# A change to a kernel

A Trainium2 kernel in raw Bass. Each change is traced through the code before it is run; then its result is given, and at the end why.

## The inputs

From the reference program:

~~~python
D_MODEL = 1024
BATCH = 1
SEQ = 512
DEPTH = 1
HEAD_DIM = 64
NSA_HEADS = 8
NSA_KV_HEADS = 2
NSA_GROUP = NSA_HEADS // NSA_KV_HEADS
CMP_BLOCK = 32
CMP_STRIDE = 16
CMP_HIDDEN = 256
SLC_BLOCK = 64
N_SELECT = 16
WINDOW = 512
NSA_Q_BLOCK = 64
N_BRANCH = 3
CONV_CHANNELS = 256
CONV_WIDTH = 31
GLA_HEADS = 4
GLA_KEY_DIM = 128
GLA_VALUE_DIM = 256
GLA_GATE_RANK = 16
GLA_TAU = 16.0
GLA_CHUNK = 64
REL_BUCKETS = 32
REL_MAX_DIST = 128
D_FF = -(-8 * D_MODEL // (3 * 256)) * 256
PLE_DIM = 256
EPS = 1e-6
NEG = -1e30
BIG = 1e30
D_MIX = NSA_HEADS * HEAD_DIM + CONV_CHANNELS + GLA_VALUE_DIM
IN_SPLITS = (
    NSA_HEADS * HEAD_DIM,
    NSA_KV_HEADS * HEAD_DIM, NSA_KV_HEADS * HEAD_DIM,
    NSA_KV_HEADS * HEAD_DIM, NSA_KV_HEADS * HEAD_DIM,
    NSA_KV_HEADS * HEAD_DIM, NSA_KV_HEADS * HEAD_DIM,
    NSA_HEADS * N_BRANCH,
    2 * CONV_CHANNELS,
    GLA_KEY_DIM, GLA_KEY_DIM, GLA_VALUE_DIM,
    GLA_GATE_RANK,
    GLA_VALUE_DIM,
)
D_IN = sum(IN_SPLITS)
def setup_inputs(seed=0):
    out = dict(first_inputs(seed))
    for name, value in second_inputs(seed + 1).items():
        if name != "x":
            out[name + "_2"] = value
    return out
def setup_inputs(seed=0):
    import zlib
    import numpy as np
    out = dict(_drawn_inputs(seed))
    spreads = {}
    factors = {'cmp_pos_k': 24.436,
     'cmp_b1_k': 64.0,
     'cmp_pos_v': 3.146,
     'cmp_b1_v': 8.0,
     'conv_b': 5.1,
     'conv_ln_g': 3.04,
     'conv_ln_b': 8.0,
     'gla_b_alpha': 8.0,
     'gla_norm_g': 3.86,
     'ple_norm_g': 6.85,
     'ctx_2': 3.646,
     'c_ctx_2': 5.158,
     'norm1_g_2': 3.135,
     'norm2_g_2': 15.519,
     'decay_w2_2': 46.031,
     'iclr_a2_2': 7.875,
     'k_k_2': 200.0,
     'k_a_2': 5.39,
     'gn_g_2': 64.0,
     'gn_b_2': 200.0,
     'fourier_g_2': 40.168,
     'ffn_conv_b_2': 38.456}
    for name, (base, spread) in spreads.items():
        noise = np.random.default_rng([zlib.crc32(name.encode()), seed]).standard_normal(out[name].shape)
        drawn = base * np.exp(spread * noise) if base else spread * noise
        out[name] = jnp.asarray(drawn.astype(out[name].dtype))
    for name, factor in factors.items():
        out[name] = (out[name] * factor).astype(out[name].dtype)
    return out
~~~

## The kernel

This version passes the check below. Parts that the changes do not touch are left out, as marked.

~~~python
import math
from contextlib import ExitStack, contextmanager
import numpy as np
import concourse.bass as bass
from concourse import mybir
F32 = mybir.dt.float32
ALU = mybir.AluOpType
ACT = mybir.ActivationFunctionType
AX = mybir.AxisListType
P = 128
D = 1024
KT = D // P
S = 512
CTX = 256
T2 = CTX + S
EPS = 1e-6
NEG = -1e30
NPAIR = 4
QT = S // P
NCMP = S // 16 - 1
CONV_W = 31
FT = 2816 // P
# ... lines 23 to 29 stand in the diff
    UNIT0[_n] = NUNITS
    NUNITS += _c
NUNITS_PAD = -(-NUNITS // 4) * 4
COLS = [("mix_g", 8), ("ffn_g", 8), ("ple_g", 8), ("fin_g", 8), ("b1k", 2), ("b1v", 2),
        ("posk", 16), ("posv", 16), ("conv_b", 2), ("ln_g", 2), ("ln_b", 2), ("conv_w", 2 * CONV_W),
        ("gla_b", 1), ("gla_g", 2), ("n1_g", 8), ("n2_g", 8), ("fin2_g", 8), ("ada_b", 48),
        ("c", 16), ("rconv", 36), ("w0", 8), ("a0", 8), ("k_k", 4), ("k_a", 4), ("r_k", 4),
        ("gn_g", 4), ("gn_b", 4), ("fc_w", 44 * 9), ("fc_b", 44), ("fo_g", 4)]
COL0, NCOLS = {}, 0
for _n, _c in COLS:
    COL0[_n] = NCOLS
# ... lines 41 to 44 left out
        self.eng, self.sem, self.total, self.index, self.per = eng, sem, 0, None, 0
# ... lines 46 to 48 left out
    def wait(self, engine=None):
# ... lines 50 to 66 left out
    def __init__(self, sem, tag, orders, alone=()):
        self.sem_of, self.first, self.given = {}, {}, {}
        for engine, order in orders.items():
# ... lines 70 to 88 left out
def build(nc, A, out, upto=99, dump=None, nunits=NUNITS_PAD):
    with ExitStack() as ctx:
        sem_of = {}
        def sem(name):
            if name not in sem_of:
                sem_of[name] = ctx.enter_context(nc.semaphore(name))
            return sem_of[name]
        SB_COLS = 53000
        mem = ctx.enter_context(nc.sbuf_tensor("mem", [P, SB_COLS], F32))
        psum = ctx.enter_context(nc.psum_tensor("psum", [P, 8, 512], F32))
        ps = [psum[:, b, :] for b in range(8)]
# ... lines 100 to 123 left out
        xT = base.take(KT, S)
        hT = base.take(KT, T2)
# ... lines 126 to 129 left out
        rstd = base.take(512)
# ... lines 131 to 133 left out
        def col(name, i=0, n=1):
            return cols[:, COL0[name] + i:COL0[name] + i + n]
# ... lines 136 to 182 left out
        r_gl = Region(xT.offset, xT.offset + KT * S)
# ... lines 184 to 199 left out
        units = A["units"]
        units_done = sem("units_done")
# ... lines 202 to 207 left out
        def stage(f):
            if len(built) < upto:
                built.append(f)
                stages.append([f()])
            return f
        def joined(f):
            if len(built) < upto:
                built.append(f)
                stages[-1].append(f())
            return f
        def run(eng, key, steps):
            for n, parts in enumerate(stages):
                if n:
                    eng.wait_ge(stage_done, 4 * n)
                for part in parts:
# ... lines 223 to 227 left out
        def load(eng, name, dst, src):
            eng.dma_start(dst, src).then_inc(sem("ld_" + name), 16)
# ... lines 230 to 233 left out
        def per_unit(pe, u0, count, use, body=4):
            def one(j, i):
                slot = (u0 + j) % 4
                pe.wait_ge(landed[slot], 16 * ((u0 + j) // 4 + 1 + i * (body // 4)))
                use(slot, j, i).then_inc(units_done, 1)
# ... lines 239 to 246 left out
        def product(pe, slot, rhs, dst, ready=None):
            for k in range(8):
                if ready:
                    ready(pe, k)
                last = pe.matmul(dst, ring[:, slot, k, :], rhs(k), start=(k == 0), stop=(k == 7))
            return last
        def linear_pe(pe, u0, count, rhs, bank_free, banks=4, ready=None):
            def use(slot, j, i):
                pe.wait_ge(bank_free, 4 * i + j + 1)
                return product(pe, slot, rhs, ps[j % banks], ready)
            per_unit(pe, u0, count, use)
# ... lines 258 to 264 stand in the diff
            norms[1] += KT * (shift is not None)
            pooled = pooled and source is not None
            sums = norms[3] = norms[3] + pooled
            def act(eng, steps):
                if r:
                    eng.wait_ge(summed, r)
                else:
                    eng.wait_ge(sem("eps_set"), 1)
# ... lines 273 to 278 stand in the diff
                eng.wait_ge(summed, r + 1)
                steps.link(eng.activation(rstd2[:, 0:n], ps[7][:, 0:n], ACT.Ln, scale=1.0 / D, bias=eps))
                eng.activation(rstd[:, 0:n], rstd2[:, 0:n], ACT.Exp, scale=-0.5).then_inc(rooted, 1)
                if late_rows:
                    late_rows(eng)
                if shift is not None:
                    for k in range(KT):
                        eng.wait_ge(scaled, KT * r + k + 1)
                        eng.activation(dst(k), dst(k), ACT.Identity, bias=shift(k)).then_inc(shifted, 1)
            def pool(eng, steps):
# ... lines 289 to 291 left out
                eng.sem_inc(added, 1)
            def pe(eng, steps):
                if before_sum:
                    before_sum(eng)
                if pooled:
                    eng.wait_ge(added, sums)
# ... lines 298 to 302 left out
                        eng.wait_ge(squared, KT * r + k + 1)
                        last = eng.matmul(ps[7][:, 0:n], ones, sqr[:, k, 0:n], start=(k == 0), stop=(k == KT - 1))
                last.then_inc(summed, 1)
                if after_sum:
                    after_sum(eng)
            def dve(eng, steps):
                eng.wait_ge(rooted, r + 1)
                for k in range(KT):
                    eng.scalar_tensor_tensor(dst(k), src(k), g(k), rstd[:, 0:n], ALU.mult,
                                             ALU.mult).then_inc(scaled, 1)
# ... lines 313 to 318 stand in the diff
            def ready(eng, k):
                eng.wait_ge(s, n + k + 1)
            return ready
        x_in = [sem(f"x_in{k}") for k in range(KT)]
        first_loads = []
        @stage
        def start():
            def act(eng, steps):
                for k in (1, 3):
                    eng.dma_start(xT[:, k, :], A["xT"][:, k, :]).then_inc(x_in[k], 16)
                load(eng, "consts", mem[:, ident.offset:ident.offset + 3 * P], A["consts"])
                for k in (5, 7):
                    eng.dma_start(xT[:, k, :], A["xT"][:, k, :]).then_inc(x_in[k], 16)
# ... lines 332 to 339 left out
            def sp(eng, steps):
                for k in range(0, KT, 2):
                    eng.dma_start(xT[:, k, :], A["xT"][:, k, :]).then_inc(x_in[k], 16)
# ... lines 343 to 353 left out
            first_loads.append(sp)
            return dict(act=act, pe=pe, dve=dve, pool=pool)
        @joined
        def norm1():
            return norm(lambda k: xT[:, k, :], lambda k: hT[:, k, 0:S], lambda k: col("mix_g", k),
                        source=lambda eng, k: eng.wait_ge(x_in[k], 16), pooled=False)
        UNITS = ["ga", "gq", "gk", "cg0", "cg1", "ca0", "ca1", "kc", "vc", "ks", "kw", "gr0", "gr1", "nq0", "nq1", "nq2", "nq3"]
        SLOTS = UNITS[:9] + ["nat0", "nat1", "nat2", "nat3"] + UNITS[9:]
        fr = Events(sem, "front", {
            "act": (("abs", 1), ("gates", 1), ("logged", 1), ("eq", 1), ("decays", 1), ("ek", 1), ("kept", 1), ("squared", 2),
                    ("copied", 2), ("rooted", 1), ("gla_squared", 2), ("acted", 6), ("gla_rooted", 2)),
            "pe": (("alpha", 1), ("gates_turned", 1), ("biased", 1), ("turned", 1), ("attn", 4), ("nat", 4), ("intra", 1),
                   ("u", 1), ("meaned", 1), ("inter", 1), ("summed", 1), ("hidden", 2), ("gla_summed", 2), ("small", 1)),
            "dve": (("cummed", 1), ("laid", 2), ("bias_put", 1), ("masked", 4), ("convolved", 2), ("stated", 1), ("centred", 2),
                    ("added", 4), ("scaled", 2), ("gla_out", 2), ("small_put", 1)),
        })
        @joined
        def front():
            free, swap, blocked, cleared = sem("in1_free"), sem("cmp_swap"), sem("cmp_blocked"), sem("cmp_cleared")
            u0 = UNIT0["in1"]
# ... lines 374 to 379 left out
            def pe(eng, steps):
# ... lines 381 to 383 left out
                def unit(name):
                    def use(slot, j, i):
                        bank_free(name)
                        return product(eng, slot, lambda k: hT[:, k, 0:S], bank(name), ready)
                    per_unit(eng, u0 + UNITS.index(name), 1, use)
# ... lines 389 to 446 left out
                def conv_sum(src, read, done):
                    eng.wait_ge(*fr(read, 2))
# ... lines 449 to 497 left out
                eng.wait_ge(*fr("added", 4))
# ... lines 499 to 507 left out
            def act(eng, steps):
                def out_of(name):
                    if name.startswith("nat"):
                        eng.wait_ge(*fr("nat", int(name[3]) + 1))
                    else:
                        eng.wait_ge(units_done, u0 + UNITS.index(name) + 1)
                def copied(name, z, scale=1.0):
                    out_of(name)
                    eng.activation(zT[:, z, :], bank(name), ACT.Copy, scale=scale).then_inc(free, 1)
# ... lines 517 to 538 left out
                eng.activation(gl_t[1], gl_cum, ACT.Exp, scale=1.0 / 16).then_inc(fr.of("eq"), 1)
                eng.activation(gl_dn, gl_cum[:, C - 1:S:C], ACT.Exp, scale=1.0 / 16).then_inc(fr.of("decays"), 1)
                eng.activation(gl_t[2], gl_cum, ACT.Exp, scale=-1.0 / 16).then_inc(fr.of("ek"), 1)
# ... lines 542 to 573 left out
                eng.activation(rstd, rstd2, ACT.Exp, scale=-0.5).then_inc(fr.of("rooted"), 1)
                for hp in range(2):
                    eng.wait_ge(*fr("added", 2 * hp + 2))
                    eng.activation(gl_t[hp], gl_o[:, hp, :], ACT.Square).then_inc(fr.of("gla_squared"), 1)
                out_of("gr0")
                eng.activation(gl_silu[:, 0, :], bank("gr0"), ACT.Silu).then_inc(free, 1)
                for m in range(2):
                    eng.wait_ge(*fr("scaled", m + 1))
                    eng.activation(mixT[:, 4 + m, :], cvx[:, m, :], ACT.Silu, bias=col("ln_b", m))
                eng.wait_ge(*fr("hidden", 1))
                for m in range(2):
                    eng.activation(hidk[:, m, :], ps[5][:, 64 * m:64 * m + 2 * NCMP], ACT.Silu,
                                   bias=col("b1k", m)).then_inc(fr.of("acted"), 1)
                out_of("gr1")
                eng.activation(gl_silu[:, 1, :], bank("gr1"), ACT.Silu).then_inc(free, 1)
                eng.wait_ge(*fr("hidden", 2))
                eng.wait_ge(cleared, 1)
                for m in range(2):
                    for g in range(2):
                        eng.activation(hidv[:, m, g, :, 0:NCMP], view(ps[6], 64 * m + g * NCMP, [[0, 4], [1, NCMP]]), ACT.Silu,
                                       bias=col("b1v", m)).then_inc(fr.of("acted"), 1)
# ... lines 595 to 598 left out
                for hp in range(2):
                    eng.activation(gl_t[hp], gl_t[hp], ACT.Exp, scale=-0.5).then_inc(fr.of("gla_rooted"), 1)
                for j in range(NPAIR):
                    copied(f"nq{j}", ZQ + j, scale=0.125)
            def dve(eng, steps):
# ... lines 604 to 627 left out
                def taps():
# ... lines 629 to 634 left out
                    for k in range(CONV_W):
                        for m in range(2):
# ... lines 637 to 640 left out
                            tap = lambda: eng.scalar_tensor_tensor(cva[:, m, :], cvh[:, m, k:k + S], w, cva[:, m, :],
# ... lines 642 to 677 left out
                for hp in range(2):
                    eng.wait_ge(*fr("copied", hp + 1))
                    for par in range(2):
                        o = view(gl_o[:, hp, :], par * C, [[2 * C, QT], [1, C]])
                        eng.tensor_tensor(o, o, ps[5 + par][:, hp * 256:hp * 256 + 256].rearrange(
                            "p (t c) -> p t c", t=QT), ALU.add).then_inc(fr.of("added"), 1)
                eng.wait_ge(*fr("rooted", 1))
                eng.wait_ge(*fr("centred", 2))
                for m in range(2):
                    eng.scalar_tensor_tensor(cvx[:, m, :], cvx[:, m, :], col("ln_g", m), rstd, ALU.mult,
                                             ALU.mult).then_inc(fr.of("scaled"), 1)
# ... lines 689 to 722 left out
        def attention():
# ... lines 724 to 738 left out
            def pe(eng, steps):
# ... lines 740 to 753 left out
                def turn(u):
# ... lines 755 to 758 left out
                    for g in range(2):
                        for kb in range(1 if j is None else i + 1):
                            src = sc_c[:, 4 * g:4 * g + 4].rearrange("p j n -> p (j n)") if j is None else \
# ... lines 762 to 854 left out
            def act(eng, steps):
                def exponential(u):
# ... lines 857 to 859 left out
                    if j is None:
                        for h in range(8):
                            last = eng.activation(sc_c[:, h, 0:n], sc_c[:, h, 0:n], ACT.Exp, scale=-1.0, bias=low_c[:, h:h + 1])
                    else:
                        for g in range(2):
                            a = sc[u % 2][g][:, 0:n]
                            last = eng.activation(a, a, ACT.Exp, scale=-1.0, bias=low[u % 2][:, g:g + 1])
# ... lines 867 to 876 left out
                eng.wait_ge(*fr("gla_out", 2))
                load(eng, "x_again", xT, A["xT"])
                for u in range(NU + 4):
                    if 1 <= u <= NU:
                        keep(u - 1)
                    if u >= 4 and order[u - 4][2] == 1:
                        keep_out(*order[u - 4][:2])
                    if u < NU:
                        exponential(u)
            return dict(pe=pe, dve=dve, act=act, pool=pool)
# ... lines 887 to 893 stand in the diff
            load(eng, "ctxT", ctxT, A["ctxT"])
            eng.activation(cs[:, :, 0:2], view(col("c"), 0, [[1, 8], [8, 2]]), ACT.Silu).then_inc(cond, 1)
            eng.sem_inc(got, 2)
        def ctx_squares(eng):
            arrived(eng, "ctxT")
            for k in range(KT):
                eng.activation(sqc[:, k, :], ctxT[:, k, :], ACT.Square).then_inc(ctx_squared, 1)
        def ctx_sum(eng):
            for k in range(KT):
                eng.wait_ge(ctx_squared, k + 1)
                last = eng.matmul(ps[6][:, 0:CTX], ones, sqc[:, k, :], start=(k == 0), stop=(k == KT - 1))
            last.then_inc(ctx_summed, 1)
        def ada_units(eng, n, count):
            def use(slot, b, q):
                if q == 0 and b < 11:
                    eng.wait_ge(got, b + 1)
                for k in range(2):
                    for c in range(4):
                        last = eng.matmul(ps[ada_bank(b)][32 * c:32 * c + 32, 0:P], cs[:, 2 * q + k, :],
                                          ring[:, slot, 4 * k + c, :], start=(q == 0 and k == 0), stop=(q == 3 and k == 1))
                return last
            for j in range(n, n + count):
                per_unit(eng, ada_unit(j), 1, lambda slot, _, i: use(slot, j // 4, j % 4))
# ... lines 917 to 922 left out
        def ada_row(eng, b):
            eng.wait_ge(units_done, ada_unit(4 * b + 3) + 1)
            eng.copy(modrow[:, b, :], ps[ada_bank(b)][:, 0:P]).then_inc(got, 1)
        def ada_columns(eng, steps, turn, lo, hi, banks, gained):
            eng.wait_ge(turned_, turn)
            for n, at in enumerate(range(lo, hi, 16)):
                to = min(at + 16, hi)
                steps.did(eng.tensor_tensor(mod[:, at:to, :].rearrange("p (b c) v -> p b c v", c=4),
                                            view(ps[banks[n]], 0, [[P, (to - at) // 4], [32, 4], [1, 2]]),
                                            view(col("ada_b", at), 0, [[4, (to - at) // 4], [1, 4], [0, 2]]), ALU.add))
            steps.wait()
            for n, at, v, g in gained:
                eng.scalar_tensor_tensor(gains[:, n, :], mod[:, at:at + 8, v], 1.0, col(g, 0, 8), ALU.add, ALU.mult)
# ... lines 936 to 938 left out
        def residual(tag, rhs, ktiles=8, gate=None, ready=None, primed=False, before=None):
            free = sem("residual_free")
            u0, per, r = UNIT0[tag], -(-ktiles // 8), 12 * residuals[0]
            residuals[0] += 1
            def pe(eng, steps):
# ... lines 944 to 953 left out
                per_unit(eng, u0, 8 * per, use, body=4 * per)
            def dve(eng, steps):
# ... lines 956 to 959 left out
                with eng.Fori(0, 2) as i:
                    for m in range(4):
                        eng.wait_ge(units_done, u0 + 4 * (per - 1) + m + 1 + 4 * per * i)
                        x = xT[:, 4 * i + m, :]
                        if gate is None:
                            ins = eng.tensor_tensor(x, x, ps[m], ALU.add)
                        else:
                            ins = eng.scalar_tensor_tensor(x, ps[m], gate(4 * i + m), x, ALU.mult, ALU.add)
                        ins.then_inc(free, 1)
            return dict(pe=pe, dve=dve)
        def added():
            s, n = sem("residual_free"), 12 * (residuals[0] - 1) + 4
            def source(eng, k):
                eng.wait_ge(s, n + k + 1)
            return source
        @stage
# ... lines 976 to 1031 stand in the diff
        r3 = r2.remainder()
        pT = r3.take(2, S)
        pj = r3.take(KT, S)
        gt = r3.take(4, S)
        @joined
        def ple_project():
            free = sem("pp_free")
            u0 = UNIT0["pleproj"]
            def pe(eng, steps):
                arrived(eng, "pT")
                eng.wait_ge(got, 9)
# ... lines 1043 to 1050 left out
                per_unit(eng, u0, 2, use)
            def act(eng, steps):
                load(eng, "pT", pT, A["pT"])
                eng.sem_inc(free, 4)
                for j in range(2):
                    eng.wait_ge(units_done, u0 + j + 1)
                    for m in range(4):
                        eng.copy(pj[:, 4 * j + m, :], ps[4 + m]).then_inc(free, 1)
            return dict(pe=pe, act=act)
        @joined
        def down1():
            multiplied = sem("f1_multiplied")
            def ready(eng, k):
                if k == 0:
                    eng.wait_ge(multiplied, FT)
            return residual("down1", lambda k: actT[:, k, :], ktiles=FT, ready=ready)
        @joined
        def norm_ple():
            def between(eng):
                eng.wait_ge(sem("pp_free"), 12)
            def after(eng):
                ada_turn(eng, 0, 5, (4, 6))
                ada_units(eng, 28, 4)
            def columns(eng, steps):
                ada_columns(eng, steps, 1, 0, 24, (4, 6), ((0, 8, 0, "n1_g"), (1, 8, 1, "n1_g")))
                eng.tensor_scalar(omka, col("k_a", 0, 4), -1.0, 1.0, ALU.mult, ALU.add)
                eng.wait_ge(ctx_rooted, 1)
                eng.reciprocal(rstdc, rstdc2)
            return norm(lambda k: xT[:, k, :], lambda k: hT[:, k, 0:S], lambda k: col("ple_g", k), source=added(),
                        before_sum=between, after_sum=after, late_rows=lambda eng: ada_row(eng, 7), columns=columns)
        @joined
        def ple_gate():
            free, sig, mixed = sem("pg_free"), sem("pg_sig"), sem("pg_mixed")
            u0 = UNIT0["ple"]
            ready = normed()
            def pe(eng, steps):
                linear_pe(eng, u0, 8, lambda k: hT[:, k, 0:S], free, ready=ready)
            def act(eng, steps):
                eng.sem_inc(free, 4)
                with eng.Fori(0, 2) as i:
                    for m in range(4):
                        eng.wait_ge(units_done, u0 + 4 * i + m + 1)
# ... lines 1093 to 1096 left out
            def dve(eng, steps):
                eng.sem_inc(mixed, 4)
                with steps.loop(2, 4) as i:
                    for m in range(4):
                        eng.wait_ge(sig, 4 * i + m + 1)
                        steps.link(eng.tensor_tensor(gt[:, m, :], gt[:, m, :], pj[:, 4 * i + m, :], ALU.mult))
                        eng.tensor_tensor(xT[:, 4 * i + m, :], xT[:, 4 * i + m, :], gt[:, m, :], ALU.add)\
                           .then_inc(mixed, 1)
            return dict(pe=pe, act=act, dve=dve)
        @joined
        def norm_final1():
            def between(eng):
                ada_units(eng, 32, 4)
            def rows(eng):
                ada_row(eng, 8)
            return norm(lambda k: xT[:, k, :], lambda k: xT[:, k, :], lambda k: col("fin_g", k),
                        source=lambda eng, k: eng.wait_ge(sem("pg_mixed"), 4 + k + 1),
# ... lines 1114 to 1146 left out
        def norm_x():
# ... lines 1148 to 1151 left out
            def rows(eng):
                for b in (9, 10, 11):
                    ada_row(eng, b)
                eng.sem_inc(sem("in2_free"), 4)
            def columns(eng, steps):
                ada_columns(eng, steps, 2, 24, 48, (4, 5), ((2, 32, 0, "n2_g"),))
            return norm(lambda k: xT[:, k, :], lambda k: hT[:, k, CTX:T2], lambda k: gains[:, 0, k:k + 1],
                        shift=lambda k: mod[:, k, 0:1], source=lambda eng, k: eng.wait_ge(s, n + k + 1), pooled=False,
# ... lines 1160 to 1162 left out
        def norm_ctx():
# ... lines 1164 to 1167 left out
            def act(eng, steps):
                for k in range(KT):
                    eng.wait_ge(ctx_scaled, k + 1)
                    eng.activation(hT[:, k, 0:CTX], hT[:, k, 0:CTX], ACT.Identity, bias=mod[:, k, 1:2]).then_inc(ctx_shifted, 1)
# ... lines 1172 to 1174 left out
        def project2():
            free, free_ctx, tapped = sem("in2_free"), sem("in2_free_ctx"), sem("in2_tapped")
            scaled_, squared, summed, varied, rooted = (sem("kk_" + x) for x in (
                "scaled", "squared", "summed", "varied", "rooted"))
            u0 = UNIT0["in2"]
# ... lines 1180 to 1187 left out
            def pieces(m):
                q, hp = m // 4, m % 4
                dst = (rC, kC, vC)[q]
# ... lines 1191 to 1219 left out
            def act(eng, steps):
                taps = [0]
                def first_taps(m):
                    eng.wait_ge(free, m + 5)
                    eng.wait_ge(free_ctx, max(m - 3, 0) + 4)
                    for dst, src, n in pieces(m):
                        eng.activation(dst, view(src, 0, [[C, n], [1, C]]), ACT.Copy, scale=col("rconv", m)).then_inc(tapped, 1)
# ... lines 1227 to 1233 left out
                def key_roots(hp):
                    eng.wait_ge(varied, hp + 1)
                    eng.activation(kroot[:, hp % 2, :], kroot[:, hp % 2, :], ACT.Sqrt).then_inc(rooted, 1)
                for m in range(19):
                    eng.wait_ge(units_done, u0 + m + 1)
# ... lines 1239 to 1258 left out
            def dve(eng, steps):
# ... lines 1260 to 1264 left out
                for m in range(14):
                    if m in both:
                        eng.wait_ge(units_done, u0 + m + 1)
# ... lines 1268 to 1274 left out
                for hp in range(4):
                    eng.tensor_scalar(kkC[:, :, hp, :], kC[:, :, hp, :], col("k_k", hp), None, ALU.mult).then_inc(scaled_, 1)
                eng.wait_ge(scaled_, 4)
                for hp0 in (0, 2):
# ... lines 1279 to 1285 left out
                    for hp in (hp0, hp0 + 1):
                        eng.wait_ge(rooted, hp + 1)
# ... lines 1288 to 1293 left out
        def fourier():
# ... lines 1295 to 1300 left out
            def act(eng, steps):
# ... lines 1302 to 1314 left out
                eng.activation(rstd2, rstd, ACT.Sqrt).then_inc(e.of("rooted"), 1)
# ... lines 1316 to 1336 left out
            def dve(eng, steps):
                eng.wait_ge(*e("summed", 1))
                eng.tensor_scalar(rstd, ps[0], 1.0 / 512, EPS, ALU.mult, ALU.add).then_inc(e.of("varied"), 1)
                eng.wait_ge(*e("rooted", 1))
# ... lines 1341 to 1344 left out
            low_rank_waits.append((e("varied", 1), e("out", 4)))
            return dict(act=act, pe=pe, dve=dve)
        @joined
        def low_rank():
            made, read, rated, used = (sem("lr_" + x) for x in ("made", "read", "rated", "used"))
            def pe(eng, steps):
# ... lines 1351 to 1355 left out
                for d in range(2):
                    r = slice(64 * d, 64 * d + 64)
                    for hp in range(4):
                        for wgt, src in ((wl, lw), (al, la)):
                            b = 2 * (n % 4)
                            if n >= 4:
                                eng.wait_ge(read, n - 3)
# ... lines 1363 to 1366 left out
                            eng.matmul(ps[b + 1][:, 0:256], w, src[r, 512:T2], start=True, stop=True).then_inc(made, 1)
                            n += 1
            def act(eng, steps):
                n = 0
                for d in range(2):
                    for hp in range(4):
# ... lines 1373 to 1376 left out
                        eng.activation(sig[d][:, 8:12, hp, :], ps[b + 1][:, 0:256].rearrange("p (c t) -> p c t", c=4),
                                       ACT.Sigmoid, bias=bias).then_inc(read, 1)
# ... lines 1379 to 1386 left out
                        eng.activation(aT[:, k % 2, 512:T2], ps[b + 1][:, 0:256], ACT.Sigmoid, bias=bias).then_inc(read, 1)
                        n += 1
            def dve(eng, steps):
                for d in range(2):
                    for hp in range(4):
                        k = 4 * d + hp
                        eng.wait_ge(read, 2 * k + 2)
# ... lines 1394 to 1429 left out
        def rwkv():
# ... lines 1431 to 1468 left out
            def dst(at, hp, r, lo=0, width=C, per=C):
                pair, slot = at
                lo += slot * P + (hp % 2) * per
                return psum[r, 2 * pair + hp // 2, lo:lo + width]
# ... lines 1473 to 1711 left out
            def act(eng, steps):
                def exps(d, it):
# ... lines 1714 to 1722 left out
                    eng.activation(s["dk"][it % 4], s["cum"][:, :, at], ACT.Exp, scale=-DEC).then_inc(q["exps"], 1)
# ... lines 1724 to 1789 left out
            def pool(eng, steps):
# ... lines 1791 to 1820 left out
                def added(c):
                    eng.tensor_tensor(sig[0][:, c], sig[0][:, c], sig[1][:, c], ALU.add)
# ... lines 1823 to 1865 left out
        def rwkv_out():
# ... lines 1867 to 1873 left out
            def act(eng, steps):
# ... lines 1875 to 1880 left out
                for hp in range(4):
                    eng.wait_ge(*e("summed", hp + 1))
                    eng.activation(groot[hp], ps[4 + hp], ACT.Ln, scale=1.0 / 64, bias=eps_rw).then_inc(e.of("logged"), 1)
                eng.wait_ge(*e("logged", 4))
                for hp in range(4):
                    eng.activation(groot[hp], groot[hp], ACT.Exp, scale=-0.5).then_inc(e.of("rooted"), 1)
# ... lines 1887 to 1902 left out
            def dve(eng, steps):
# ... lines 1904 to 1912 left out
                for hp in range(4):
                    g = gcen[:, hp, :]
                    eng.wait_ge(*e("rooted", hp + 1))
# ... lines 1916 to 1922 left out
                    eng.sem_inc(sem("residual_free"), 1)
# ... lines 1924 to 1935 left out
        def norm_ffn2():
            return norm(lambda k: xT[:, k, :], lambda k: hT[:, k, 0:S], lambda k: gains[:, 2, k:k + 1], source=added(),
                        rows=lambda eng: eng.sem_inc(sem("f2_free"), 4),
# ... lines 1939 to 1947 left out
        def ffn2():
            free, padded, convolved, silued, conv_used, used = (sem("f2_" + x) for x in (
                "free", "padded", "convolved", "silued", "conv_used", "used"))
            u0 = UNIT0["ffn2"]
# ... lines 1952 to 1955 left out
            def act(eng, steps):
                def grids(i, f):
                    for j in (2 * f, 2 * f + 1):
                        eng.wait_ge(units_done, u0 + 4 * i + j + 1)
# ... lines 1960 to 1963 left out
                def silu(i, f):
                    eng.wait_ge(convolved, 4 * i + 2 * f + 1)
                    eng.wait_ge(used, 2 * i + f + 1)
                    eng.activation(csil[:, f, :], cacc[:, 2 * f].rearrange("p y x -> p (y x)"), ACT.Silu,
                                   bias=fcb[:, bass.ds(2 * i + f, 1)]).then_inc(silued, 1)
# ... lines 1969 to 1976 left out
            def dve(eng, steps):
                def taps(i, f):
                    for j in (2 * f, 2 * f + 1):
                        eng.wait_ge(padded, 4 * i + j + 1)
                    for tap in range(9):
                        for j in (2 * f, 2 * f + 1):
                            w = fcw[:, tap, bass.ds(2 * i + f + FT * (j % 2), 1)]
                            src = pad[:, j, tap // 3:tap // 3 + 8, tap % 3:tap % 3 + 64]
# ... lines 1985 to 1992 left out
                def gated(i, f):
                    eng.wait_ge(silued, 2 * i + f + 1)
# ... lines 1995 to 2009 left out
                eng.sem_inc(sem("residual_free"), 4)
# ... lines 2011 to 2016 left out
        def down2():
            used = sem("f2_used")
            def ready(eng, k):
                if k == 0:
                    eng.wait_ge(sem("f2_free"), 4 + 2 * FT)
                eng.wait_ge(used, 2 + min(k + 1, FT))
            return residual("down2", lambda k: act2T[:, k, :], ktiles=FT, gate=lambda m: mod[:, 40 + m, 0:1], ready=ready,
                            primed=True)
        @joined
        def norm_final2():
            return norm(lambda k: xT[:, k, :], lambda k: xT[:, k, :], lambda k: col("fin2_g", k), source=added())
        named = dict(locals())
# ... lines 2029 to 2041 left out
        def _(eng):
            for f in first_loads:
                f(eng, None)
            for j in range(4):
                eng.dma_start(ring[:, j], units[j]).then_inc(landed[j], 16)
            with eng.Fori(1, nunits // 4) as i:
                for j in range(4):
                    eng.wait_ge(units_done, 4 * i + (j - 3))
                    eng.dma_start(ring[:, j], units[4 * i + j]).then_inc(landed[j], 16)
            if out is not None:
                scaled, n0 = norms[2]
                for k in range(KT):
                    eng.wait_ge(scaled, n0 + k + 1)
                    eng.dma_start(out[:, k, :], xT[:, k, :]).then_inc(sem("stored"), 16)
            eng.wait_ge(stage_done, 4 * len(stages))
            for n, (name, dst) in enumerate(dump or []):
                eng.dma_start(dst, named[name]).then_inc(sem("dumped"), 16)
# ... lines 2059 to 2063 left out
def _thirds_last(units):
    u = units.reshape(2, 4, 3, P, 8, P)
    return np.concatenate([u[:, :, 0:2].reshape(2, 8, P, 8, P), u[:, :, 2]], axis=1).reshape(-1, P, 8, P)
def _tiles(w):
# ... lines 2068 to 2071 left out
    return full.reshape(kp // D, 8, P, mp // P, P).transpose(3, 0, 2, 1, 4).reshape(-1, P, 8, P)
def _columns(v):
    return np.ascontiguousarray(v.reshape(-1, P).T)
# ... lines 2075 to 2077 left out
def layout(x):
    g = {k: np.asarray(v, np.float32) for k, v in x.items()}
    A = {}
# ... lines 2081 to 2084 left out
    nq = np.concatenate([nq[:, 64 * h:64 * h + 64] for h in heads], axis=1)
    ga = np.concatenate([ga, np.zeros((D, 16), np.float32), ng, np.zeros((D, P - 56), np.float32)], axis=1)
    units = {}
    units["in1"] = _tiles(np.concatenate([ga, gq, gk, cu[:, 256:], cu[:, :256], kc, vc, ks, kw, gr, nq], axis=1))
    wo = g["w_out"][0]
    wo = np.concatenate([wo[64 * h:64 * h + 64] for h in heads] + [wo[512:]], axis=0)
    units["out1"] = _tiles(wo)
    def pairs(a, b):
        return np.stack([_tiles(a), _tiles(b)], axis=1).reshape(-1, P, 8, P)
    units["ffn1"] = pairs(g["ffn_w_gate"][0], g["ffn_w_up"][0])
    units["down1"] = _thirds_last(_tiles(g["ffn_w_down"][0]))
    pp = g["ple_w_proj"][0].reshape(2, P, 2, 4, P).transpose(2, 1, 3, 0, 4).reshape(2, P, 8, P)
# ... lines 2097 to 2106 stand in the diff
    units["in2"] = _tiles(np.concatenate([w2[:, 512:], w2[:, :512]], axis=1))
    units["out2"] = _tiles(g["w_out_2"][0])
    units["ffn2"] = pairs(g["ffn_w_up_2"][0][:, :2816], g["ffn_w_up_2"][0][:, 2816:])
    units["down2"] = _thirds_last(_tiles(g["ffn_w_down_2"][0]))
    units = np.concatenate([units[name] for name, _ in STREAM])
    A["units"] = np.concatenate([units, np.zeros((NUNITS_PAD - len(units), P, 8, P), np.float32)])
    assert len(units) == NUNITS
    A["wn"] = np.concatenate([vs, vw, gv], axis=1).reshape(8, P, 512).transpose(1, 0, 2)
    A["xT"] = g["x"][0].T.reshape(8, P, S).transpose(1, 0, 2)
    ident = np.eye(P, dtype=np.float32)
    two = np.kron(np.eye(2), np.ones((64, 64))).astype(np.float32)
    A["consts"] = np.concatenate([ident, np.ones((P, P), np.float32), two], axis=1)
# ... lines 2119 to 2122 left out
    A["cw1"] = np.stack([g["cmp_w1_" + n][0].reshape(16, P, 256).transpose(1, 0, 2) for n in "kv"])
    A["cw2"] = np.stack([g["cmp_w2_" + n][0].reshape(2, P, 64).transpose(1, 0, 2) for n in "kv"])
# ... lines 2125 to 2127 left out
    A["ctxT"] = g["ctx_2"][0].T.reshape(8, P, CTX).transpose(1, 0, 2)
    A["w_low"] = g["decay_w2_2"][0].reshape(P, 512)
    A["a_low"] = g["iclr_a2_2"][0].reshape(P, 512)
    A["g2w"] = g["gate_g2_2"][0]
    ang = 2 * np.pi * np.outer(np.arange(S), np.arange(S)) % (2 * np.pi * S) / S
    A["dft"] = (np.stack([np.cos(ang), -np.sin(ang)]) / math.sqrt(S)).reshape(2, 4, P, S).transpose(2, 0, 1, 3)
    ang = 2 * np.pi * np.outer(np.arange(C), np.arange(C)) / C
    A["dft64"] = np.concatenate([np.kron(np.eye(2), f(ang) / 8) for f in (np.cos, np.sin)], axis=1)
    s, t = np.arange(C)[:, None], np.arange(C)[None, :]
    before, upto = s < t, s <= t
    fwd = np.stack([1.0 * upto, -1.0 * before, upto, before])
    rev = np.stack([1.0 * upto.T, -1.0 * before.T, upto.T, before.T])
    A["masks"] = np.concatenate([np.stack([fwd, rev]).transpose(2, 0, 1, 3)] * 2, axis=0)
    lv = [1.0 * (before & (s // 2 == t // 2))]
    for b in (2, 4, 8, 16):
        lv.append(1.0 * (before & (s // (2 * b) == t // (2 * b)) & (s // b != t // b)).T)
    lv.append(1.0 * (before & (s // 32 != t // 32)))
    lv = np.stack(lv)
    lv2 = lv.transpose(0, 2, 1)
    A["lev"] = np.concatenate([np.stack([lv, lv2]).transpose(2, 0, 1, 3)] * 2, axis=0)
    A["eye"] = np.tile(np.eye(C), (2, 1))
    A["reset"] = np.tile((np.arange(4 * C) % C != 0), (P, 1))
    A["pT"] = g["p"][0, 0].T.reshape(2, P, S).transpose(1, 0, 2)
    c = {"mix_g": g["mix_norm_g"], "ffn_g": g["ffn_norm_g"], "ple_g": g["ple_norm_g"], "fin_g": g["final_norm_g"],
# ... lines 2152 to 2155 left out
         "c": np.concatenate([g["c_2"], g["c_ctx_2"][None]]), "rconv": g["rwkv_conv_w_2"][0],
         "w0": g["decay_w0_2"][0], "a0": g["iclr_a0_2"][0], "k_k": g["k_k_2"], "k_a": g["k_a_2"],
         "r_k": g["r_k_2"].reshape(1, 512), "gn_g": g["gn_g_2"], "gn_b": g["gn_b_2"],
         "fc_w": g["ffn_conv_w_2"][0].reshape(9, -1), "fc_b": g["ffn_conv_b_2"],
         "fo_g": g["fourier_g_2"]}
    A["cols"] = np.concatenate([_columns(c[name]) for name, _ in COLS], axis=1)
    return {k: np.ascontiguousarray(v, dtype=np.float32) for k, v in A.items()}
def kernel(**inputs):
# ... lines 2164 to 2167 left out
    A = {k[3:]: nc.dram_tensor(k, v.shape, F32, kind="ExternalInput").ap() for k, v in arrays.items()}
# ... lines 2169 to 2171 left out
    return np.ascontiguousarray(r.results[0]["out_0"].transpose(2, 1, 0).reshape(1, S, D))
~~~

## The check

Each version is built for the chip and then run in the instruction-level simulator with its race detector on. The run must end, and the outputs must be finite and agree with the reference within bounds. A version can fail by a data race, a semaphore race, a deadlock, NaN or inf, wrong values, a read of memory that it has not written, or a refusal by the build. The simulator fills memory that was never written with NaN and refuses most reads of bytes that still belong to an earlier tile.

## Change 1, to the kernel above

~~~diff
--- before.py
+++ after.py
@@ -23,7 +23,7 @@
 C = 64
 NCH = S // C
 TOEP = 639
-STREAM = [("in1", 17), ("out1", 8), ("ada", 8), ("ffn1", 2 * FT + 20), ("pleproj", 2), ("down1", 24),
+STREAM = [("in1", 17), ("out1", 8), ("ffn1", 2 * FT + 28), ("pleproj", 2), ("down1", 24),
           ("ada7", 4), ("ple", 8), ("ada8", 4), ("ada9", 4), ("ada10", 4), ("ada11", 4), ("in2", 19), ("out2", 8), ("ffn2", 2 * FT), ("down2", 24)]
 UNIT0, NUNITS = {}, 0
 for _n, _c in STREAM:
@@ -258,7 +258,7 @@
         norms, residuals = [0, 0, None, 0], [0]
         norm_sems = [sem("norm_" + x) for x in ("squared", "added", "summed", "rooted", "scaled", "shifted")]
         def norm(src, dst, g, n=S, shift=None, source=None, pooled=True, before_sum=None, after_sum=None,
-                 rows=None, late_rows=None, columns=None):
+                 rows=None, late_rows=None, columns=None, folded=False):
             squared, added, summed, rooted, scaled, shifted = norm_sems
             r, shifts = norms[0], norms[1]
             norms[0] += 1
@@ -273,6 +273,8 @@
                 for k in range(KT):
                     if source:
                         source(eng, k)
+                    if folded:
+                        eng.activation(dst(k), src(k), ACT.Copy, scale=g(k)).then_inc(scaled, 1)
                     eng.activation(sqr[:, k, 0:n], src(k), ACT.Square).then_inc(squared, 1)
                 if rows:
                     rows(eng)
@@ -313,6 +315,8 @@
                 if columns:
                     columns(eng, steps)
             norms[2] = (scaled, KT * r) if shift is None else (shifted, shifts)
+            if folded:
+                return dict(act=act, pool=pool), pe, lambda eng: eng.wait_ge(rooted, r + 1)
             return dict(act=act, pe=pe, dve=dve, **(dict(pool=pool) if pooled else {}))
         def normed():
             s, n = norms[2]
@@ -887,7 +891,7 @@
         cond, got, turned_, ctx_squared, ctx_summed, ctx_varied, ctx_rooted = (sem("ada_" + x) for x in (
             "cond", "got", "turned", "ctx_squared", "ctx_summed", "ctx_varied", "ctx_rooted"))
         def ada_unit(n):
-            return UNIT0["ada"] + n if n < 8 else UNIT0["ffn1"] + 3 * (n - 8) + 2 if n < 28 else UNIT0[f"ada{n // 4}"] + n % 4
+            return UNIT0["ffn1"] + 2 * n + 1 if n < 28 else UNIT0[f"ada{n // 4}"] + n % 4
         def ada_bank(b):
             return 6 if b == 11 else 4 + b % 2
         def ada_start(eng):
@@ -976,56 +980,65 @@
         def out1():
             parts = residual("out1", lambda k: mixT[:, k, :], before=lambda eng: arrived(eng, "x_again"))
             return dict(act=lambda eng, steps: ada_start(eng), **parts)
+        folds = []
         r2 = base.remainder()
         actT = r2.take(FT, S)
         sil = r2.take(2, S)
         @joined
         def norm_ffn():
-            def after(eng):
-                eng.wait_ge(cond, 1)
-                ada_units(eng, 0, 8)
-            def rows(eng):
-                ada_row(eng, 0)
-                ada_row(eng, 1)
-            return norm(lambda k: xT[:, k, :], lambda k: hT[:, k, 0:S], lambda k: col("ffn_g", k), source=added(),
-                        after_sum=after, late_rows=rows)
+            parts, sums, rooted = norm(lambda k: xT[:, k, :], lambda k: hT[:, k, 0:S], lambda k: col("ffn_g", k),
+                                       source=added(), folded=True)
+            folds.append((sums, rooted))
+            return parts
         @joined
         def ffn1():
-            multiplied, silued = sem("f1_multiplied"), sem("f1_silued")
+            rescaled, upped, multiplied, silued = (sem("f1_" + x) for x in ("rescaled", "upped", "multiplied", "silued"))
             u0 = UNIT0["ffn1"]
             ready = normed()
+            sums, rooted = folds[-1]
             def unit(p, half):
-                return u0 + 2 * p + half + min(p, 20)
+                return u0 + 2 * p + half + min(2 * p + half, 28)
+            out_added = added()
             def pe(eng, steps):
+                out_added(eng, 4)
                 for p in range(FT):
-                    for half, read in ((0, silued), (1, multiplied)):
+                    for half, read in ((0, rescaled), (1, upped)):
                         def use(slot, j, i):
                             if p >= 2:
                                 eng.wait_ge(read, p - 1)
                             return product(eng, slot, lambda k: hT[:, k, 0:S], ps[2 * (p % 2) + half], ready)
                         per_unit(eng, unit(p, half), 1, use)
-                    if p < 20:
-                        ada_units(eng, 8 + p, 1)
+                        if p == half == 0:
+                            sums(eng, steps)
+                            eng.wait_ge(cond, 1)
+                        if p < 14:
+                            ada_units(eng, 2 * p + half, 1)
                     if p == 2:
                         ctx_sum(eng)
             def act(eng, steps):
                 for p in range(FT):
-                    eng.wait_ge(units_done, unit(p, 0) + 1)
-                    if p >= 2:
-                        eng.wait_ge(multiplied, p - 1)
-                    eng.activation(sil[:, p % 2, :], ps[2 * (p % 2)], ACT.Silu).then_inc(silued, 1)
+                    eng.wait_ge(rescaled, p + 1)
+                    eng.activation(sil[:, p % 2, :], sil[:, p % 2, :], ACT.Silu).then_inc(silued, 1)
                     if p == 0:
                         ctx_squares(eng)
                     if p == 4:
                         eng.wait_ge(ctx_varied, 1)
                         eng.activation(rstdc2, rstdc2, ACT.Sqrt).then_inc(ctx_rooted, 1)
-                    if p % 4 == 0 and p:
-                        ada_row(eng, 1 + p // 4)
+                    if p % 2 == 0 and 2 <= p <= 14:
+                        ada_row(eng, p // 2 - 1)
             def dve(eng, steps):
+                rooted(eng)
                 for p in range(FT):
+                    g = sil[:, p % 2, :]
+                    eng.wait_ge(units_done, unit(p, 0) + 1)
+                    if p >= 2:
+                        eng.wait_ge(multiplied, p - 1)
+                    eng.tensor_tensor(g, ps[2 * (p % 2)], rstd, ALU.mult).then_inc(rescaled, 1)
                     eng.wait_ge(units_done, unit(p, 1) + 1)
+                    eng.tensor_tensor(actT[:, p, :], ps[2 * (p % 2) + 1], rstd, ALU.mult).then_inc(upped, 1)
+                    eng.wait_ge(upped, p + 1)
                     eng.wait_ge(silued, p + 1)
-                    eng.tensor_tensor(actT[:, p, :], sil[:, p % 2, :], ps[2 * (p % 2) + 1], ALU.mult).then_inc(multiplied, 1)
+                    eng.tensor_tensor(actT[:, p, :], actT[:, p, :], g, ALU.mult).then_inc(multiplied, 1)
                     if p == 3:
                         ctx_root(eng, steps)
             return dict(pe=pe, act=act, dve=dve)
@@ -2097,10 +2110,8 @@
     units["pleproj"] = pp
     units["ple"] = _tiles(g["ple_w_gate"][0])
     ada = g["ada_w_2"][0].reshape(4, 2, P, 12, 512).transpose(3, 0, 2, 1, 4).reshape(48, P, 8, P)
-    units["ada"] = ada[0:8]
-    both = units["ffn1"].reshape(FT, 2, P, 8, P)
-    units["ffn1"] = np.concatenate([np.concatenate([both[0:20], ada[8:28, None]], axis=1).reshape(-1, P, 8, P),
-                                    both[20:].reshape(-1, P, 8, P)])
+    units["ffn1"] = np.concatenate([np.stack([units["ffn1"][0:28], ada[0:28]], axis=1).reshape(-1, P, 8, P),
+                                    units["ffn1"][28:]])
     for b in range(7, 12):
         units[f"ada{b}"] = ada[4 * b:4 * b + 4]
     w2 = g["w_in_2"][0]
~~~

### Trace

1. Hunks in order.
 - STREAM: "ada" (8) is removed and ffn1 grows from 2*FT+20 to 2*FT+28.
 - `norm`: gains `folded`. ACT writes `dst(k) = src(k)*g(k)` and increments `scaled`. The return value becomes act/pool, the pe function, and a wait on `rooted`.
 - `ada_unit`: new formula for n < 28.
 - `norm_ffn`: folded, with no after_sum and no rows.
 - `ffn1`: semaphores `rescaled` and `upped`, buffers `sil`, `actT`, `rstd`, banks 0-3 (products), 4-5 (ada), 7 (sum), new row timing.
 - `layout`: interleaves 28 ffn units with 28 ada units.

2. Stream arithmetic. FT = 2816/128 = 22, so there are 44 ffn units. Old: 8 + 64 = 72. New: 44 + 28 = 72. The later UNIT0 values and NUNITS do not move. With t = 2p+half, `unit` gives u0 + t + min(t, 28): t=0 gives 0, t=1 gives 2, t=27 gives 54, t=28 gives 56, t=43 gives 71. `ada_unit(n)` gives 1, 3, ..., 55. `np.stack([ffn[0:28], ada[0:28]], axis=1).reshape` lays out f0, a0, f1, a1, ..., and ffn 28 lands at 56. Indices and data agree.

3. Does PE consume in stream order? In p=0 half 0 it runs unit 0, then sums (no ring unit), then ada 0 at index 1. Half 1 runs 2 and 3. At p=13 half 1: 54, then ada 27 at 55. At p=14: 56. `units_done` therefore rises in ring order, and every `units_done` wait of value index+1 means that unit.

4. First trip, bank 0. The out1 residual uses ps[0..3] and DVE reads ps[0] for tile 4. Is the first ffn product ordered after that read? `out_added(eng, 4)` was built with residuals[0] = 1, so n = 4 and the wait is `residual_free >= 9`: 4 initial plus tiles 0..4. Bank 0 is free then. Bank 1 (tile 5) is written only by unit(0,1), after unit(0,0) has passed `ready(7)`, scaled >= 16. ACT gives that only after `source(eng, 7)`, tile 7 added. Banks 2 and 3 follow. All four banks are covered.

5. `scaled` now has ACT as incrementer in round 1. Round 0 by DVE gave 8 in an earlier stage. ACT brings 9..16. Round 2 on DVE starts after `rooted` 3, which follows round 2's sum on PE, behind all ffn1 products. Waits 9..16 cannot be met by foreign increments.

6. hT is written earlier than before: ACT folds tile 0 while PE still reads mixT for out1. Could mixT share bytes with hT? The place of mixT is not printed. In `front`, though, ACT writes `mixT[:, 4 + m, :]` before gr1 and the nq units, whose products read `hT[:, k, 0:S]`, so those rows are apart. `ctxT` is loaded before the old DVE write of hT and read in ffn1 after it, so it cannot share either. Readers of the old hT contents sit in stages before out1's `@stage`.

7. Does the norm cycle close? ACT: `ada_start`, then eight Copy/Square pairs, then a wait on summed >= 2. PE: of the norm's semaphores, unit(0,0) needs only scaled 9..16, which ACT issues before that wait. Then `sums` waits for `added` from the pool part, which is returned. `summed` arrives, ACT computes rstd, and DVE passes `rooted(eng)`. `cond` comes from ACT's earlier `ada_start`. No cycle. The Copy with a per-partition scale has the same form as `first_taps`.

8. Loss of DVE and PE parts in norm_ffn: the DVE work is replaced by the fold and PE's by `sums`. How `run` skips absent keys is left out; residual already returns no act, so parts are partial elsewhere. `sums` takes (eng, steps) and is called so. The lambda's `rooted` and `r` are norm's own.

9. ffn1 DVE, p=0: waits units_done for unit(0,0), writes sil[0] = ps[0]*rstd, rescaled 1. ACT waits rescaled 1, applies Silu in place, silued 1. DVE writes actT[0] = ps[1]*rstd, upped 1, then waits upped 1 (its own RAW, which the Trainium skill's Vector engine page says needs a semaphore) and silued 1, and multiplies. p=2: the sil[0] rewrite waits multiplied >= 1, so tile 0's product has read it. p=21: multiplied >= 20, tile 19 on slot 1. Each tensor_tensor has one PSUM input or none, and 4-byte data throughout.

10. PE bank reuse: p=2 half 0 waits rescaled >= 1 (ps[0] read at p=0), half 1 waits upped >= 1 (ps[1] read). p=21 waits 20 for p=19, bank pair 2/3. Exact. down1's first matmul waits multiplied >= 22, which lies after upped 22 and rescaled 22.

11. ada rows. Old: rows 0, 1 in norm, 2..6 at p=4..20. New: p=2,4,...,14 gives rows 0..6, seven in all. got = 2 + 7 = 9, matching `eng.wait_ge(got, 9)` in ple_project. Block b starts at p = 2b and needs got >= b+1, rows 0..b-2. Row b-2 is copied at ACT's p = 2b-2 and waits ada_unit(4(b-2)+3), consumed at p = 2b-3. Case b=2: PE at p=4 needs row 0, which ACT copies at p=2 after ada 3 (p=1). Case b=6: PE at p=12 needs row 4, copied at p=10 after ada 19 (p=9). Nothing waits forward. Since bank 4+b%2 is reused only after row b-2, reads and writes of one bank stay apart.

12. ada accumulation crosses ffn products over four units. Could a start flag clear its bits? Banks 4/5 are used by ada alone; products use 0-3, the sum 7, ctx 6. The PSUM page of the Trainium skill confines a clear to the written bank and quadrants, and c = 0..3 take separate quadrants. The partial sums survive.

13. Context path. ACT squares at p=0 after silu 0. PE's `ctx_sum` at p=2 needs them; before it PE needed from ffn1's DVE only rescaled and upped 1. DVE's ctx_root at p=3 follows silued 4, and ACT at p=4 needs rescaled 5, which DVE gives after ctx_root, itself needing only ctx_summed from p=2. ACT's row 0 at p=2 needs ada 3. No loop. The body of ctx_root is left out.

14. rstd lifetime: DVE reads it to p=21. Round 2 writes it after down1's sum, which waits multiplied 22. hT is rewritten by norm_ple after the same chain. sqr is protected in round 2 by summed >= 2, now raised inside ffn1.

15. Values: (x*g) @ W * rstd equals (x*rstd*g) @ W, because rstd depends on the token, which is the free column of both ps and rstd. Gate and up are each scaled before Silu and the product.

16. Weighing. No fault was found. The riskiest new access is the early product into ps[0] while out1's residual drains, closed by `out_added(eng, 4)`; next is ACT's early write of hT, supported by the order in `front`. The forecast is that the version passes.

Verdict before the run: it passes the check (chance of passing: 90 in 100).

### Result

The version passed the check. It also gave the right result on a Trainium2 chip.

## Why change 1 passed

A near version failed with a data race:

~~~text
PsumBankConflict: PSUM bank conflict (core 0): PE WRITE(psum) and the earlier DVE READ(psum) both use PSUM bank 0, partitions 0-31, and nothing orders them: the earlier instruction is DVE instruction #386 and engine PE is only synchronized with DVE instructions through #385.
Prior Instruction I-9181 : DVE TensorTensor out=[dt.float32@mem_set:R[DVE_tmp_9188][[53000, 128], [1, 512]]] in=[dt.float32@mem_set:R[DVE_tmp_9188][[53000, 128], [1, 512]], dt.float32@psum_set:[[4096, 128], [1, 512]]] op=AluOpType.add  update:S[residual_free]++1
[cut]
~~~

From that version to this one:

~~~diff
--- before.py
+++ after.py
@@ -999,5 +999,7 @@
             def unit(p, half):
                 return u0 + 2 * p + half + min(2 * p + half, 28)
+            out_added = added()
             def pe(eng, steps):
+                out_added(eng, 4)
                 for p in range(FT):
                     for half, read in ((0, rescaled), (1, upped)):
~~~

The place most likely to break is PSUM bank 0 at the switch from `out1` to `ffn1`. `out1` adds its tiles from `ps[0]` to `ps[3]` in two trips, so DVE reads bank 0 for tile 4. The folded norm lets PE start `ffn1` before `rooted`: `ready(0)` follows only ACT's first Copy, whose `source(eng, 0)` waits for `residual_free >= 5`, tile 0 added. Here `out_added(eng, 4)` makes PE wait for 4 + 4 + 1 = 9, tiles 0 to 4 added, before it writes bank 0. Banks 1 to 3 follow `ready(7)`, which needs tile 7 added.

The near version lacks `out_added = added()` and its call. Its message names a PE write and a DVE `TensorTensor` add from PSUM that updates `residual_free`, both on bank 0, with PE synchronized only through #385. #386 is likely tile 4's add and #385 tile 3's. The rule is the checker's, stated in the message. The PSUM page of the Trainium skill agrees: two engines on one bank and quadrant collide and must be ordered by semaphore.

The rest holds by count: stream indices reach 71, `got` reaches 2 + 7 = 9, and `rstd` scales a token column, so it commutes with the product.

The trace in hindsight. The forecast was right. Step 4 decided it: it derived the wait for 9 on `residual_free` and matched bank 0 to tile 4, exactly the pair in the near version's message. Step 16 named the same access as the riskiest. Step 6 is the weakest: mixT's place is not printed, and its argument covers only the rows `mixT[:, 4 + m, :]` through ACT's program order, while the PE lines are left out. The pass settles that doubt, along with step 8's reliance on the unprinted part of `run` and step 13's on the unprinted body of `ctx_root`.

To carry over. When a norm is folded past a matmul so that PE no longer waits for the whole reduction, check for each PSUM bank the last read by the previous stage, and that some wait of PE covers that tile rather than only the first one.
